# A change to a kernel

A Trainium2 kernel in Tile for eight cores. Each change is traced through the code before it is run; then its result is given, and at the end why.

## The inputs

From the reference program:

~~~python
D_MODEL = 1024
BATCH = 1
SEQ = 512
DEPTH = 1
PLE_DIM = 256
D_MIX = D_MODEL
HEAD_DIM = 64
RMS_EPS = 1e-6
CONV_W = D_MIX // 4
CONV_K = 3
NSA_HEADS = 6
NSA_KV_HEADS = 2
NSA_GROUP = NSA_HEADS // NSA_KV_HEADS
NSA_W = NSA_HEADS * HEAD_DIM
NSA_KV_W = NSA_KV_HEADS * HEAD_DIM
CMP_BLOCK = 32
CMP_STRIDE = 16
SLC_BLOCK = 64
SLC_TOPK = 16
WIN = 512
Q_BLOCK = 128
FORCE_SCORE = 1e4
DIL_PAIRS = ((128, 1), (512, 4), (2048, 16))
DIL_HEADS_PER_PAIR = 2
DIL_HEADS = DIL_HEADS_PER_PAIR * len(DIL_PAIRS)
DIL_W = DIL_HEADS * HEAD_DIM
DIL_BLOCK = 128
IN_SIZES = ((CONV_W,) * 4
            + (NSA_W,) + (NSA_KV_W,) * 6
            + (NSA_HEADS * 3, NSA_W)
            + (DIL_W,) * 4)
D_IN = sum(IN_SIZES)
kernel_name = "hymba_conv_nsa_dilated_hybrid"
_drawn_inputs = setup_float32
def setup_float32(seed: int = 0) -> dict:
    key = jax.random.key(0)
    ks = jax.random.split(key, 13)
    f32 = jnp.float32
    x = jax.random.normal(ks[0], (BATCH, SEQ, D_MODEL), f32)
    p = jax.random.normal(ks[1], (DEPTH, BATCH, SEQ, PLE_DIM), f32)
    norm_mix = 1.0 + 0.05 * jax.random.normal(ks[2], (DEPTH, D_MODEL), f32)
    w_in = jax.random.normal(ks[3], (DEPTH, D_MODEL, D_IN), f32) * D_MODEL ** -0.5
    conv_w = jax.random.normal(ks[4], (DEPTH, CONV_K, CONV_W), f32) * CONV_K ** -0.5
    conv_b = 0.02 * jax.random.normal(ks[5], (DEPTH, CONV_W), f32)
    cmp_pe = 0.5 * jax.random.normal(ks[6], (DEPTH, 2, CMP_BLOCK, HEAD_DIM), f32)
    cmp_w1 = jax.random.normal(ks[7], (DEPTH, 2, CMP_BLOCK * HEAD_DIM, HEAD_DIM), f32) * (CMP_BLOCK * HEAD_DIM) ** -0.5
    cmp_w2 = jax.random.normal(ks[8], (DEPTH, 2, HEAD_DIM, HEAD_DIM), f32) * HEAD_DIM ** -0.5
    w_out = jax.random.normal(ks[9], (DEPTH, D_MIX, D_MODEL), f32) * D_MIX ** -0.5
    w_ple_gate = jax.random.normal(ks[10], (DEPTH, D_MODEL, D_MODEL), f32) * D_MODEL ** -0.5
    w_ple_proj = jax.random.normal(ks[11], (DEPTH, PLE_DIM, D_MODEL), f32) * PLE_DIM ** -0.5
    norm_final = 1.0 + 0.05 * jax.random.normal(ks[12], (D_MODEL,), f32)
    return {"x": x, "p": p, "norm_mix": norm_mix, "w_in": w_in, "conv_w": conv_w,
            "conv_b": conv_b, "cmp_pe": cmp_pe, "cmp_w1": cmp_w1, "cmp_w2": cmp_w2,
            "w_out": w_out, "w_ple_gate": w_ple_gate, "w_ple_proj": w_ple_proj,
            "norm_final": norm_final}
def setup_float32(seed=0):
    import zlib
    import numpy as np
    out = dict(_drawn_inputs(seed))
    spreads = {}
    factors = {'conv_b': 8.0}
    for name, (base, spread) in spreads.items():
        noise = np.random.default_rng([zlib.crc32(name.encode()), seed]).standard_normal(out[name].shape)
        drawn = base * np.exp(spread * noise) if base else spread * noise
        out[name] = __import__('jax').numpy.asarray(drawn.astype(out[name].dtype))
    for name, factor in factors.items():
        out[name] = (out[name] * factor).astype(out[name].dtype)
    return out
def setup_inputs():
    return {k: jnp.asarray(v).astype(jnp.bfloat16) for k, v in setup_float32(0).items()}
~~~

## The kernel

This version passes the check below.

~~~python
import ml_dtypes
import numpy as np
from concourse import mybir, bass
BF = mybir.dt.bfloat16
F32 = mybir.dt.float32
I32 = mybir.dt.int32
AF = mybir.ActivationFunctionType
OP = mybir.AluOpType
AX = mybir.AxisListType
ET = mybir.EngineType
NEG = -1.0e30
ENGS = {ET.PE, ET.Activation, ET.DVE, ET.Pool}
EPS = 1e-6
GRP = [list(range(8))]
C_AB, C_AC, C_AH, C_AZ = 0, 256, 512, 768
C_NQ, C_KC, C_VC = 1024, 1408, 1536
C_KV = 1664
C_G, C_NZ = 2176, 2194
C_DQ, C_DK, C_DV, C_DZ = 2578, 2962, 3346, 3730
def input_shard_spec():
    return {"p": (None, None, ("core_a", "core_b", "hbm"), None)}
class Ctx:
    pass
def bc_mid(ap, n):
    return ap.unsqueeze(1).to_broadcast([ap.shape[0], n] + list(ap.shape[1:]))
def bc_last(ap, n):
    return ap.unsqueeze(len(ap.shape)).to_broadcast(list(ap.shape) + [n])
def silu_rows(c, pool, ps, rs, out, rows=slice(0, 128), nm="z"):
    nc = c.nc
    zh = pool.tile([128, 512], F32, name="zh", tag="zh", bufs=2)
    th = pool.tile([128, 512], F32, name="th", tag="th", bufs=2)
    nc.vector.scalar_tensor_tensor(zh[rows], ps, 0.5, rs, op0=OP.mult, op1=OP.mult)
    nc.scalar.activation(th[rows], zh[rows], AF.Tanh)
    if len(out.shape) == 3:
        v = lambda t: t[rows].rearrange("p (s t) -> p s t", s=8)
        nc.vector.scalar_tensor_tensor(out, v(th), 1.0, v(zh), op0=OP.add, op1=OP.mult)
    else:
        nc.vector.scalar_tensor_tensor(out, th[rows], 1.0, zh[rows], op0=OP.add, op1=OP.mult)
def proj_fm(c, psum, w, c0, m):
    nc = c.nc
    ps = psum.tile([128, 512], F32, name="pp", tag="pp", bufs=4)
    for k in range(8):
        nc.tensor.matmul(ps[0:m], lhsT=w[:, k, c0:c0 + m], rhs=c.xgv[:, k, :], start=(k == 0), stop=(k == 7))
    return ps
def warm(c, psum, n):
    if n:
        wu = psum.tile([128, 256], F32, name="wu", tag="T", bufs=2)
        for i in range(n):
            c.nc.tensor.matmul(wu[:], lhsT=c.ones[:], rhs=c.ones2[:], start=True, stop=True)
def prep(c, psum, pool, krows, w):
    nc = c.nc
    if krows is not None:
        c.ksc = pool.tile([128, 1], F32, name="ksc")
        nc.vector.memset(c.ksc[:], 1.0)
        nc.vector.memset(c.ksc[krows], 0.125)
    gp = psum.tile([128, 16], BF, name="gp", tag="T", bufs=2)
    nc.tensor.transpose(gp[:], c.gr[:], c.ident[0:16, 0:16])
    nc.vector.tensor_copy(c.g16[:], gp[:, 0:8])
    ss = psum.tile([128, 512], F32, name="ss", tag="pp", bufs=4)
    pp = psum.tile([128, 512], F32, name="pp", tag="pp", bufs=4)
    def xg(t0, t1):
        sl = slice(8 * t0, 8 * t1)
        nc.vector.tensor_tensor(c.xg[:, sl].rearrange("p (t k) -> p t k", k=8), c.xT[:, sl].rearrange("p (t k) -> p t k", k=8),
                                bc_mid(c.g16[:], t1 - t0), op=OP.mult)
    def sumsq(t0, t1):
        for k in range(8):
            nc.tensor.matmul(ss[:, t0:t1], lhsT=c.ones[:], rhs=c.sqv[:, k, t0:t1], start=(k == 0), stop=(k == 7))
    def proj(t0, t1):
        for k in range(8):
            nc.tensor.matmul(pp[:, t0:t1], lhsT=w[:, k, :], rhs=c.xgv[:, k, t0:t1], start=(k == 0), stop=(k == 7))
    for q in range(3):
        nc.scalar.activation(c.sq[:, 1024 * q:1024 * q + 1024], c.xT[:, 1024 * q:1024 * q + 1024], AF.Square)
    for q in range(3):
        xg(128 * q, 128 * q + 128)
    nc.vector.tensor_tensor(c.sq[:, 3072:4096], c.xT[:, 3072:4096], c.xT[:, 3072:4096], op=OP.mult)
    xg(384, 512)
    nc.vector.tensor_copy(c.gf32[:], gp[:, 8:16])
    warm(c, psum, 10)
    sumsq(0, 256)
    proj(0, 256)
    warm(c, psum, 4)
    sumsq(256, 384)
    sumsq(384, 512)
    proj(256, 512)
    c.rs = pool.tile([128, 512], F32, name="rs")
    ln = pool.tile([128, 512], F32, name="ln")
    nc.scalar.activation(ln[:], ss[:], AF.Ln, scale=1.0 / 1024.0, bias=c.eps[:])
    nc.scalar.activation(c.rs[:], ln[:], AF.Exp, scale=-0.5)
    nc.scalar.preload_act_table_set("exp_and_others")
    rsb = pool.tile([1, 512], BF, name="rsb")
    nc.gpsimd.tensor_copy(rsb[:], c.rs[0:1])
    c.rsb = rsb
    for n in range(8):
        nc.gpsimd.tensor_scalar(c.gfd[:, n], c.ident[:], c.gf32[:, n:n + 1], None, op0=OP.mult)
    return pp
def rstd_tok(c, psum, pool, perms):
    nc = c.nc
    n = len(perms)
    pt = psum.tile([128, 16], F32, name="rt", tag="T", bufs=2)
    for i, sl in enumerate(perms):
        nc.tensor.matmul(pt[:, i:i + 1], lhsT=c.rsb[0:1, sl], rhs=c.ones[0:1, 0:1], start=True, stop=True)
    rsT = pool.tile([128, n], F32, name="rsT")
    nc.vector.tensor_copy(rsT[:], pt[:, 0:n])
    return rsT
def s2_prefetch(c, S):
    nc = c.nc
    wo = c.ins["w_out"][0]
    nc.sync.dma_start(out=c.pr[:], in_=c.ins["p"][0, 0])
    nc.sync.dma_start(out=c.wp[:], in_=c.ins["w_ple_proj"][0].rearrange("(k p) n -> p k n", p=128))
    nc.sync.dma_start(out=c.wo[0:64, 2:4, :], in_=wo[640:768, :].rearrange("(j r) n -> r j n", j=2))
    nc.sync.dma_start(out=c.wo[64:128, 2:4, :], in_=wo[768:896, :].rearrange("(j r) n -> r j n", j=2))
    nc.sync.dma_start(out=c.wo[:, 6:8, :], in_=wo[0:256, :].rearrange("(j r) n -> r j n", j=2))
    nc.sync.dma_start(out=c.wo[0:64, 4:6, :], in_=wo[256:640, :].rearrange("(g r) n -> r g n", g=2)[128:192])
    nc.sync.dma_start(out=c.wo[64:128, 4:6, :], in_=wo[896:1024, :].rearrange("(j r) n -> r j n", j=2))
    nc.sync.dma_start(out=c.wo[:, 0:2, :], in_=wo[256:640, :].rearrange("(g r) n -> r g n", g=2)[0:128])
    wg = c.ins["w_ple_gate"][0].rearrange("(k p) n -> p k n", p=128)
    for q in range(4):
        nc.sync.dma_start(out=c.wg[:, 2 * q:2 * q + 2, :], in_=wg[:, 2 * q:2 * q + 2, :])
    nc.gpsimd.tensor_copy(c.xown[:], c.xTv[:, :, 64 * S:64 * S + 64])
def s2_pre(c, psum):
    nc = c.nc
    ptp = psum.tile([128, 128], BF, name="ptp", tag="T", bufs=2)
    for k in range(2):
        nc.tensor.transpose(ptp[:, 64 * k:64 * k + 64], c.pr[:, 128 * k:128 * k + 128], c.ident[0:64, 0:64])
    nc.vector.tensor_copy(c.pT[:], ptp[:].rearrange("p (k t) -> p k t", k=2))
    ppp = psum.tile([128, 8, 64], F32, name="ppp", tag="pp", bufs=4)
    for n in range(8):
        for k in range(2):
            nc.tensor.matmul(ppp[:, n], lhsT=c.wp[:, k, 128 * n:128 * n + 128], rhs=c.pT[:, k], start=(k == 0), stop=(k == 1))
    nc.scalar.activation(c.pph[:], ppp[:], AF.Copy, scale=0.5)
def role_A(c, S):
    g, b = S // 2, S % 2
    nc, tc, ins = c.nc, c.tc, c.ins
    win = ins["w_in"][0].rearrange("(k p) n -> p k n", p=128)
    with tc.sbuf_pool(name="a%d" % S, bufs=1) as pool, tc.psum_pool(name="aps%d" % S, bufs=1) as psum:
        w1 = pool.tile([128, 8, 128], BF, name="wA1")
        w2 = pool.tile([128, 8, 128], BF, name="wA2")
        w3 = pool.tile([128, 8, 128], BF, name="wA3")
        wv = pool.tile([128, 8, 73], BF, name="wAv")
        ks = C_KV + 256 * b + 64 * g
        q0 = C_NQ + 192 * g
        nc.scalar.dma_start(out=w2[:, :, 0:64], in_=win[:, :, ks:ks + 64])
        nc.scalar.dma_start(out=w2[:, :, 64:128], in_=win[:, :, q0 + 128:q0 + 192])
        nc.scalar.dma_start(out=w3[:], in_=win[:, :, q0:q0 + 128])
        nc.sync.dma_start(out=wv[:, :, 0:64], in_=win[:, :, ks + 128:ks + 192])
        nc.sync.dma_start(out=wv[:, :, 64:73], in_=win[:, :, C_G + 9 * g:C_G + 9 * g + 9])
        nc.sync.dma_start(out=w1[:, :, 0:64], in_=win[:, :, C_KC + 64 * g:C_KC + 64 * g + 64])
        nc.sync.dma_start(out=w1[:, :, 64:128], in_=win[:, :, C_VC + 64 * g:C_VC + 64 * g + 64])
        cw1 = pool.tile([128, 32, 64], BF, name="cw1")
        pen = pool.tile([32, 2, 64], BF, name="pen")
        nc.sync.dma_start(out=pen[:], in_=ins["cmp_pe"][0].rearrange("v l e -> l v e"))
        for kv in range(2):
            nc.sync.dma_start(out=cw1[64 * kv:64 * kv + 64], in_=ins["cmp_w1"][0, kv].rearrange("(l e) o -> e l o", e=64))
        cw2 = pool.tile([128, 128], BF, name="cw2")
        for h in range(2):
            nc.sync.dma_start(out=cw2[0:64, 64 * h:64 * h + 64], in_=ins["cmp_w2"][0, 0])
        nc.sync.dma_start(out=cw2[64:128, 0:64], in_=ins["cmp_w2"][0, 1])
        s2_prefetch(c, S)
        with tc.manual_schedule(engines=ENGS):
            nc.gpsimd.memset(c.E_out[64:128, :, 64:128], 0.0)
            nc.gpsimd.memset(c.E_out[:, :, 128:192], 0.0)
            cmask = pool.tile([128, 2, 32], F32, name="cmask")
            nc.gpsimd.memset(cmask[:], NEG)
            for ib in range(2):
                nc.gpsimd.affine_select(out=cmask[:, ib], in_=cmask[:, ib], pattern=[[16, 32]], compare_op=OP.is_ge,
                                        fill=0.0, base=30 - 128 * (2 * b + ib), channel_multiplier=-1)
            hk = c.zt[0:64, 1024:1056]
            hv = c.zt[:, 1056:1152].rearrange("p (h n) -> p h n", h=3)
            vz = c.zt[0:96, 1152:1344].rearrange("p (h n) -> p h n", h=3)
            p2 = prep(c, psum, pool, slice(0, 64), w2)
            rs = c.rs
            kq = pool.tile([128, 512], BF, name="kq")
            nc.vector.scalar_tensor_tensor(kq[:], p2[:], c.ksc[:], rs[:], op0=OP.mult, op1=OP.mult)
            k0, k1 = c.zt[:, 0:512], c.zt[:, 512:1024]
            nc.vector.tensor_copy(k1[64:128], kq[0:64])
            nc.vector.tensor_copy(k0[0:64], kq[0:64])
            p3 = proj_fm(c, psum, w3, 0, 128)
            q01 = pool.tile([128, 512], BF, name="q01")
            nc.vector.tensor_tensor(q01[:], p3[:], rs[:], op=OP.mult)
            V = pool.tile([128, 4, 64], BF, name="V")
            gt = pool.tile([128, 4, 9], F32, name="gt")
            hq = [(q01, k0), (q01, k1), (kq, k1)]
            own = [2 * b, 2 * b + 1]
            order = (3, 2, 1, 0)
            st = {}
            den = pool.tile([128, 4, 3], F32, name="den")
            def stage_S(i):
                n = 128 * (i + 1)
                P = {}
                for h in (2, 0, 1):
                    qt, kt = hq[h]
                    sp = psum.tile([128, 512], F32, name="S", tag="pp", bufs=4)
                    nc.tensor.matmul(sp[:, 0:n], lhsT=qt[:, 128 * i:128 * i + 128], rhs=kt[:, 0:n],
                                     start=True, stop=False)
                    nc.tensor.matmul(sp[:, n - 128:n], lhsT=c.ident[:], rhs=c.tri[:], start=False, stop=True)
                    nm = pool.tile([128, 1], F32, name="nm", tag="nm", bufs=6)
                    nc.vector.tensor_reduce(nm[:], sp[:, 0:n], axis=AX.X, op=OP.max, negate=True)
                    pr = pool.tile([128, 512], BF, name="pr", tag="pr", bufs=12)
                    nc.scalar.activation(pr[:, 0:n], sp[:, 0:n], AF.Exp, bias=nm[:], accum_out=den[:, i, h:h + 1])
                    P[h] = pr
                st[i] = P
            def stage_N(hi, lo):
                sc = pool.tile([128, 2, 3], F32, name="sc", tag="sc", bufs=2)
                nc.vector.reciprocal(sc[:], den[:, lo:hi + 1])
                gv = gt[:, lo:hi + 1].rearrange("p i (h b) -> p i h b", b=3)[:, :, :, 1 + b]
                nc.vector.tensor_tensor(sc[:], sc[:], gv, op=OP.mult)
                for i in (hi, lo):
                    n = 128 * (i + 1)
                    Ps = []
                    for h in range(3):
                        ps_ = pool.tile([128, 512], BF, name="ps", tag="ps", bufs=12)
                        nc.vector.tensor_scalar(ps_[:, 0:n], st[i][h][:, 0:n], sc[:, i - lo, h:h + 1], None, op0=OP.mult)
                        Ps.append(ps_)
                    st[i] = Ps
            def stage_T(i):
                n = 128 * (i + 1)
                out = []
                for h in range(3):
                    tp = psum.tile([128, 512], BF, name="T", tag="T" if h < 2 else "pp", bufs=2 if h < 2 else 4)
                    for j in range(i + 1):
                        nc.tensor.transpose(tp[:, 128 * j:128 * j + 128], st[i][h][:, 128 * j:128 * j + 128], c.ident[:])
                    pt = pool.tile([128, 512], BF, name="pt", tag="pt", bufs=12)
                    (nc.vector.tensor_copy if h == 0 else nc.scalar.copy)(pt[:, 0:n], tp[:, 0:n])
                    out.append(pt)
                st[i] = out
            def stage_O(i):
                o = psum.tile([128, 256], F32, name="O", tag="O", bufs=2)
                for h in range(3):
                    r0 = 64 if h == 1 else 0
                    dst = o[r0:r0 + 64, 0:128] if h < 2 else o[0:64, 128:256]
                    for j in range(i + 1):
                        nc.tensor.matmul(dst, lhsT=V[:, j], rhs=st[i][h][:, 128 * j:128 * j + 128],
                                         start=(j == 0), stop=(j == i and i not in own))
                    if i in own:
                        nc.tensor.matmul(dst, lhsT=vz[0:96, h], rhs=st["pcT"][0:96, (i - 2 * b) * 128:(i - 2 * b) * 128 + 128],
                                         start=False, stop=True)
                nc.vector.tensor_copy(c.E_out[:, 2 * i:2 * i + 2, 0:64], o[:, 0:128].rearrange("p (s t) -> p s t", s=2))
                nc.scalar.copy(c.E_out[0:64, 2 * i:2 * i + 2, 64:128], o[0:64, 128:256].rearrange("p (s t) -> p s t", s=2))
            KC = pool.tile([128, 16, 34], BF, name="KC")
            zc = pool.tile([128, 31], F32, name="czc")
            tcn = pool.tile([128, 31], F32, name="ctn")
            kc = pool.tile([128, 32], BF, name="kcm")
            SC = pool.tile([128, 2, 3, 32], F32, name="SC")
            SCf = SC[:].rearrange("p i h n -> p (i h) n")
            def cmp_proj():
                p1 = proj_fm(c, psum, w1, 0, 128)
                pp = psum.tile([128, 32], BF, name="peT", tag="T", bufs=2)
                nc.tensor.transpose(pp[:], pen[:].rearrange("l v e -> l (v e)"), c.ident[0:32, 0:32])
                nc.vector.tensor_tensor(KC[:, :, 1:33], p1[:].rearrange("p (n j) -> p j n", j=16),
                                        rs[:].rearrange("p (n j) -> p j n", j=16), op=OP.mult)
                nc.scalar.copy(KC[:, :, 0], pp[:, 0:16])
                nc.scalar.copy(KC[:, :, 33], pp[:, 16:32])
            def cmp_mm():
                for kv in range(2):
                    r = slice(64 * kv, 64 * kv + 64)
                    pc = psum.tile([128, 64], F32, name="pc%d" % kv, tag="O", bufs=2)
                    for l in range(32):
                        if l < 16:
                            nc.tensor.matmul(pc[r, 0:32], lhsT=cw1[r, l], rhs=KC[r, l, 0:32], start=(l == 0), stop=False, skip_group_check=True)
                        else:
                            nc.tensor.matmul(pc[r, 1:33], lhsT=cw1[r, l], rhs=KC[r, l - 16, 2:34], start=False, stop=(l == 31), skip_group_check=True)
                    st["pc%d" % kv] = pc
            def cmp_h():
                for kv in range(2):
                    r, pc = slice(64 * kv, 64 * kv + 64), st["pc%d" % kv]
                    nc.vector.tensor_scalar(zc[r], pc[r, 1:32], pc[r, 0:1], pc[r, 32:33], op0=OP.add, op1=OP.add)
                nc.scalar.activation(tcn[:], zc[:], AF.Tanh, scale=0.5)
                nc.vector.scalar_tensor_tensor(hk[:, 0:31], tcn[0:64], 1.0, zc[0:64], op0=OP.add, op1=OP.mult)
                nc.vector.scalar_tensor_tensor(hv[64:128, :, 0:31], bc_mid(tcn[64:128], 3), 1.0, bc_mid(zc[64:128], 3), op0=OP.add, op1=OP.mult)
            def cmp_kv():
                pk = psum.tile([128, 32], F32, name="pk", tag="O", bufs=2)
                nc.tensor.matmul(pk[:], lhsT=cw2[0:64], rhs=hk, start=True, stop=True)
                nc.scalar.activation(kc[:], pk[:], AF.Copy, scale=0.0625)
                pvc = psum.tile([128, 64], F32, name="pvc", tag="O", bufs=2)
                nc.tensor.matmul(pvc[0:96], lhsT=hv[64:128].rearrange("p h n -> p (h n)"), rhs=cw2[64:128, 0:64], start=True, stop=True)
                for h in range(3):
                    nc.scalar.activation(vz[32 * h:32 * h + 32, h], pvc[32 * h:32 * h + 32], AF.Copy, scale=0.5)
            def cmp_S():
                sa = psum.tile([128, 2, 32], F32, name="sa", tag="O", bufs=2)
                sb = psum.tile([128, 2, 2, 32], F32, name="sb", tag="O", bufs=2)
                for ib in range(2):
                    i = 2 * b + ib
                    nc.tensor.matmul(sa[:, ib], lhsT=q01[0:64, 128 * i:128 * i + 128], rhs=kc[0:64], start=True, stop=True)
                for ib in range(2):
                    i = 2 * b + ib
                    nc.tensor.matmul(sb[:, ib, 0], lhsT=q01[64:128, 128 * i:128 * i + 128], rhs=kc[64:128], start=True, stop=True)
                    nc.tensor.matmul(sb[:, ib, 1], lhsT=kq[64:128, 128 * i:128 * i + 128], rhs=kc[64:128], start=True, stop=True)
                nc.vector.tensor_tensor(SC[:, :, 0], sa[:], cmask[:], op=OP.add)
                nc.vector.tensor_tensor(SC[:, :, 1:3], sb[:], cmask[:].unsqueeze(2).to_broadcast([128, 2, 2, 32]), op=OP.add)
                mx = pool.tile([128, 6], F32, name="cmx")
                nc.vector.tensor_reduce(mx[:], SCf, axis=AX.X, op=OP.max)
                nc.vector.tensor_scalar(mx[:], mx[:], -1.0e28, None, op0=OP.max)
                nc.vector.tensor_tensor(SCf, SCf, bc_last(mx[:], 32), op=OP.subtract)
                st["PC"] = PC = pool.tile([128, 6, 32], F32, name="PC")
                nc.scalar.activation(PC[:], SCf, AF.Exp)
            def cmp_N():
                PC = st["PC"]
                dn = pool.tile([128, 6], F32, name="cdn")
                nc.vector.tensor_reduce(dn[:], PC[:], axis=AX.X, op=OP.add)
                nc.vector.tensor_scalar(dn[:], dn[:], 1.0e-30, None, op0=OP.max)
                nc.vector.reciprocal(dn[:], dn[:])
                nc.vector.tensor_tensor(dn[:].rearrange("p (i h) -> p i h", h=3), dn[:].rearrange("p (i h) -> p i h", h=3),
                                        gt[:, 2 * b:2 * b + 2].rearrange("p i (h b) -> p i h b", b=3)[:, :, :, 0], op=OP.mult)
                st["PCb"] = PCb = pool.tile([128, 6, 32], BF, name="PCb")
                nc.vector.tensor_tensor(PCb[:], PC[:], bc_last(dn[:], 32), op=OP.mult)
            def cmp_T():
                PCb = st["PCb"]
                tpc = psum.tile([128, 256], BF, name="tpc", tag="T", bufs=2)
                for ib in range(2):
                    nc.tensor.transpose(tpc[0:96, 128 * ib:128 * ib + 128], PCb[:, 3 * ib:3 * ib + 3].rearrange("p h n -> p (h n)"), c.ident[:])
                pcT = pool.tile([96, 256], BF, name="pcT")
                nc.vector.tensor_copy(pcT[:], tpc[0:96])
                st["pcT"] = pcT
            def stage_V():
                rsT = rstd_tok(c, psum, pool, [slice(128 * i, 128 * i + 128) for i in range(4)])
                pv = psum.tile([128, 4, 73], F32, name="pv", tag="O", bufs=2)
                for i in range(4):
                    for k in range(8):
                        nc.tensor.matmul(pv[:, i], lhsT=c.xgv[:, k, 128 * i:128 * i + 128], rhs=wv[:, k, :],
                                         start=(k == 0), stop=(k == 7))
                nc.vector.tensor_tensor(gt[:], pv[:, :, 64:73], bc_last(rsT[:], 9), op=OP.mult)
                nc.vector.tensor_tensor(V[:], pv[:, :, 0:64], bc_last(rsT[:], 64), op=OP.mult)
                nc.scalar.activation(gt[:], gt[:], AF.Tanh, scale=0.5)
            stage_S(3)
            stage_V()
            stage_S(2)
            nc.vector.tensor_scalar(gt[:], gt[:], 0.5, 0.5, op0=OP.mult, op1=OP.add)
            cmp_proj()
            stage_S(1)
            cmp_mm()
            cmp_h()
            stage_S(0)
            stage_N(3, 2)
            cmp_kv()
            stage_T(3)
            cmp_S()
            stage_N(1, 0)
            stage_T(2)
            cmp_N()
            stage_T(1)
            if b == 0:
                stage_O(3)
            stage_T(0)
            s2_pre(c, psum)
            if b == 0:
                stage_O(2)
                cmp_T()
                stage_O(1)
                stage_O(0)
            else:
                stage_O(1)
                cmp_T()
                stage_O(0)
                stage_O(3)
                stage_O(2)
def role_C(c, S):
    j = S - 4
    nc, tc, ins = c.nc, c.tc, c.ins
    win = ins["w_in"][0].rearrange("(k p) n -> p k n", p=128)
    def hc(base, p):
        o = base + 64 * (2 * p + j)
        return win[:, :, o:o + 64]
    with tc.sbuf_pool(name="c%d" % S, bufs=1) as pool, tc.psum_pool(name="cps%d" % S, bufs=1) as psum:
        wqk = [pool.tile([128, 8, 128], BF, name="wqk%d" % p) for p in range(3)]
        wv = pool.tile([128, 8, 192], BF, name="wv")
        a, cl, col = np.arange(128)[:, None, None], np.arange(4)[None, :, None], np.arange(256)[None, None, :]
        d = 4 * (a % 32) + cl
        bad = np.where(col < 128, (col < d) | (a < 32), col - 128 > d)
        q, k = np.arange(128)[:, None], np.arange(128)[None, :]
        masks = np.concatenate([np.where(bad, NEG, 0.0).reshape(128, 1024), np.where((k > q) | ((q - k) % 4 != 0), NEG, 0.0)], axis=1)
        mdram = nc.inline_tensor(masks.astype(ml_dtypes.bfloat16), name="masks%d" % S)
        mB = pool.tile([128, 1152], BF, name="mB")
        m4 = mB[:, 1024:1152]
        mBv = mB[:, 0:1024].rearrange("p (c n) -> p c n", c=4)
        wz = pool.tile([128, 8, 128], BF, name="wz")
        for p in range(3):
            eng = nc.sync if p else nc.scalar
            eng.dma_start(out=wqk[p][:, :, 0:64], in_=hc(C_DQ, p))
            eng.dma_start(out=wqk[p][:, :, 64:128], in_=hc(C_DK, p))
        nc.sync.dma_start(out=mB[:], in_=mdram[:, :])
        for p in range(3):
            nc.sync.dma_start(out=wv[:, :, 64 * p:64 * p + 64], in_=hc(C_DV, p))
        for p in range(2):
            nc.sync.dma_start(out=wz[:, :, 64 * p:64 * p + 64], in_=hc(C_DZ, p))
        s2_prefetch(c, S)
        with tc.manual_schedule(engines=ENGS):
            zq = c.zt[:, 0:2048].rearrange("p (c g a) -> p c g a", c=4, g=4)
            nc.gpsimd.memset(c.E_out[0:64, :, 64:128], 0.0)
            nc.gpsimd.memset(c.E_out[:, :, 128:192], 0.0)
            p0 = prep(c, psum, pool, slice(64, 128), wqk[0])
            rs = c.rs
            k0 = c.zt[:, 2048:2560]
            qk = [None] + [(c.zt[:, o:o + 512], c.zt[:, o + 512:o + 1024]) for o in (2560, 3584)]
            perm = lambda ap: ap.rearrange("p (c a) -> p a c", c=4)
            nat = lambda ap: ap.rearrange("p (a c) -> p a c", c=4)
            nm = pool.tile([128, 3, 4], F32, name="cnm")
            den = pool.tile([128, 3, 4], F32, name="cden")
            P0 = pool.tile([128, 4, 256], BF, name="P0")
            P12 = pool.tile([128, 2, 4, 128], BF, name="P12")
            def qk_evac(pi, ps):
                q, k = qk[pi]
                nc.vector.tensor_tensor(perm(q[0:64]), nat(ps[0:64]), nat(rs[0:64]), op=OP.mult)
                nc.vector.scalar_tensor_tensor(perm(k[0:64]), nat(ps[64:128]), 0.125, nat(rs[64:128]), op0=OP.mult, op1=OP.mult)
            def S12(pi):
                q, k = qk[pi]
                mm = c.tri[:] if pi == 1 else m4
                sp = psum.tile([128, 4, 128], F32, name="S12", tag="pp", bufs=4)
                for cc in range(4):
                    cs = slice(128 * cc, 128 * cc + 128)
                    nc.tensor.matmul(sp[:, cc], lhsT=q[:, cs], rhs=k[:, cs], start=True, stop=False)
                    nc.tensor.matmul(sp[:, cc], lhsT=c.ident[:], rhs=mm, start=False, stop=True)
                nc.vector.tensor_reduce(nm[:, pi], sp[:], axis=AX.X, op=OP.max, negate=True)
                for cc in range(4):
                    nc.scalar.activation(P12[:, pi - 1, cc], sp[:, cc], AF.Exp, bias=nm[:, pi, cc:cc + 1], accum_out=den[:, pi, cc:cc + 1])
            for ag in range(4):
                src = p0[0:64, 128 * ag:128 * ag + 128].rearrange("p (a c) -> p c a", c=4)
                r_ = rs[0:64, 128 * ag:128 * ag + 128].rearrange("p (a c) -> p c a", c=4)
                nc.vector.tensor_tensor(zq[0:64, :, ag, 32 * ag:32 * ag + 32], src, r_, op=OP.mult)
            nc.vector.scalar_tensor_tensor(k0[0:64], p0[64:128], 0.125, rs[64:128], op0=OP.mult, op1=OP.mult)
            p1 = proj_fm(c, psum, wqk[1], 0, 128)
            qk_evac(1, p1)
            for cc in range(4):
                sp = psum.tile([128, 256], F32, name="S0", tag="pp", bufs=4)
                nc.tensor.matmul(sp[:], lhsT=c.ident[:], rhs=mBv[:, cc], start=True, stop=False)
                nc.tensor.matmul(sp[:, 128:256], lhsT=zq[:, cc, 0], rhs=k0[:, 0:128], start=False, stop=False)
                for ag in range(1, 4):
                    nc.tensor.matmul(sp[:], lhsT=zq[:, cc, ag], rhs=k0[:, 128 * ag - 128:128 * ag + 128], start=False, stop=(ag == 3))
                nc.vector.tensor_reduce(nm[:, 0, cc:cc + 1], sp[:], axis=AX.X, op=OP.max, negate=True)
                nc.scalar.activation(P0[:, cc], sp[:], AF.Exp, bias=nm[:, 0, cc:cc + 1], accum_out=den[:, 0, cc:cc + 1])
            p2 = proj_fm(c, psum, wqk[2], 0, 128)
            qk_evac(2, p2)
            S12(1)
            sl = [slice(128 * i, 128 * i + 128) for i in range(4)] + [bass.DynSlice(i, 128, step=4) for i in range(4)]
            rsT = rstd_tok(c, psum, pool, sl)
            pva = psum.tile([128, 4, 64], F32, name="pva", tag="pp", bufs=4)
            for i in range(4):
                for k in range(8):
                    nc.tensor.matmul(pva[:, i], lhsT=c.xgv[:, k, 128 * i:128 * i + 128], rhs=wv[:, k, 0:64], start=(k == 0), stop=(k == 7))
            S12(2)
            V0 = pool.tile([128, 4, 64], BF, name="V0")
            nc.vector.tensor_tensor(V0[:], pva[:], bc_last(rsT[:, 0:4], 64), op=OP.mult)
            pvb = psum.tile([128, 4, 128], F32, name="pvb", tag="pp", bufs=4)
            for i in range(4):
                for k in range(8):
                    nc.tensor.matmul(pvb[:, i], lhsT=c.xgv[:, k, bass.DynSlice(i, 128, step=4)], rhs=wv[:, k, 64:192], start=(k == 0), stop=(k == 7))
            M = pool.tile([128, 4], F32, name="cM")
            nc.vector.tensor_tensor(M[:], nm[:, 0], nm[:, 1], op=OP.min)
            nc.vector.tensor_tensor(M[:], M[:], nm[:, 2], op=OP.min)
            e = pool.tile([128, 3, 4], F32, name="ce")
            nc.vector.tensor_tensor(e[:], bc_mid(M[:], 3), nm[:], op=OP.subtract)
            nc.scalar.activation(e[:], e[:], AF.Exp)
            V12 = pool.tile([128, 4, 128], BF, name="V12")
            nc.vector.tensor_tensor(V12[:], pvb[:], bc_last(rsT[:, 4:8], 128), op=OP.mult)
            pz = proj_fm(c, psum, wz, 0, 128)
            nc.vector.tensor_tensor(den[:], den[:], e[:], op=OP.mult)
            tot = pool.tile([128, 4], F32, name="ctot")
            nc.vector.tensor_tensor(tot[:], den[:, 0], den[:, 1], op=OP.add)
            nc.vector.tensor_tensor(tot[:], tot[:], den[:, 2], op=OP.add)
            nc.vector.reciprocal(tot[:], tot[:])
            nc.vector.tensor_tensor(e[:], e[:], bc_mid(tot[:], 3), op=OP.mult)
            Q0 = pool.tile([128, 4, 256], BF, name="Q0")
            Q12 = pool.tile([128, 2, 4, 128], BF, name="Q12")
            for cc in range(4):
                nc.vector.tensor_scalar(Q0[:, cc], P0[:, cc], e[:, 0, cc:cc + 1], None, op0=OP.mult)
            for pi in range(2):
                for cc in range(4):
                    nc.vector.tensor_scalar(Q12[:, pi, cc], P12[:, pi, cc], e[:, 1 + pi, cc:cc + 1], None, op0=OP.mult)
            szA = pool.tile([128, 512], BF, name="szA")
            silu_rows(c, pool, pz[:], rs[:], szA[:])
            PT0 = pool.tile([128, 2, 4, 128], BF, name="PT0")
            PT12 = pool.tile([128, 2, 512], BF, name="PT12")
            def tr0(s):
                tp = psum.tile([128, 512], BF, name="T", tag="T", bufs=2)
                for cc in range(4):
                    nc.tensor.transpose(tp[:, 128 * cc:128 * cc + 128], Q0[:, cc, 128 * s:128 * s + 128], c.ident[:])
                (nc.vector.tensor_copy if s else nc.scalar.copy)(PT0[:, s], tp[:].rearrange("p (c a) -> p c a", c=4))
            def tr12(pi):
                tp = psum.tile([128, 512], BF, name="T", tag="T", bufs=2)
                for cc in range(4):
                    nc.tensor.transpose(tp[:, 128 * cc:128 * cc + 128], Q12[:, pi, cc], c.ident[:])
                (nc.vector.tensor_copy if pi else nc.scalar.copy)(PT12[:, pi], tp[:])
            tr12(0)
            tr0(1)
            tr0(0)
            tr12(1)
            o01 = psum.tile([128, 512], F32, name="o01", tag="O", bufs=2)
            o2 = psum.tile([128, 512], F32, name="o2", tag="O", bufs=2)
            ov = o01[0:64].rearrange("p (c a) -> p c a", c=4)
            for cc in range(4):
                cs = slice(128 * cc, 128 * cc + 128)
                nc.tensor.matmul(o01[64:128, cs], lhsT=V12[:, cc, 0:64], rhs=PT12[:, 0, cs], start=True, stop=True)
            for ag in range(4):
                a = slice(32 * ag, 32 * ag + 32)
                if ag > 0:
                    nc.tensor.matmul(ov[:, :, a], lhsT=V0[:, ag - 1], rhs=PT0[:, 0, :, a], start=True, stop=False)
                nc.tensor.matmul(ov[:, :, a], lhsT=V0[:, ag], rhs=PT0[:, 1, :, a], start=(ag == 0), stop=True)
            for cc in range(4):
                cs = slice(128 * cc, 128 * cc + 128)
                nc.tensor.matmul(o2[64:128, cs], lhsT=V12[:, cc, 64:128], rhs=PT12[:, 1, cs], start=True, stop=True)
            dst = lambda rr, m0: c.E_out[rr, :, m0:m0 + 64].rearrange("p s (a c) -> p c s a", c=4)
            src = lambda o_, rr: o_[rr].rearrange("p (c s a) -> p c s a", c=4, s=8)
            zv = szA[:].rearrange("p (s a c) -> p c s a", s=8, c=4)
            al = slice(0, 128)
            for cc in range(4):
                nc.vector.tensor_tensor(dst(al, 0)[:, cc], src(o01, al)[:, cc], zv[:, cc], op=OP.mult)
                nc.scalar.copy(dst(slice(64, 128), 64)[:, cc], src(o2, slice(64, 128))[:, cc])
            s2_pre(c, psum)
def role_D(c, S):
    j = S - 6
    nc, tc, ins = c.nc, c.tc, c.ins
    win = ins["w_in"][0].rearrange("(k p) n -> p k n", p=128)
    with tc.sbuf_pool(name="d%d" % S, bufs=1) as pool, tc.psum_pool(name="dps%d" % S, bufs=1) as psum:
        ws = []
        for nm_, base in (("ac", C_AC + 128 * j), ("ah", C_AH + 128 * j), ("az", C_AZ + 128 * j), ("ab", C_AB + 128 * j), ("z", C_NZ + 192 * j)):
            t = pool.tile([128, 8, 128], BF, name="w" + nm_)
            ws.append(t)
            (nc.scalar if nm_ in ("ac", "ah") else nc.sync).dma_start(out=t[:], in_=win[:, :, base:base + 128])
        wz2 = pool.tile([128, 8, 128], BF, name="wz2")
        z2, z3 = C_NZ + 192 * j + 128, C_DZ + 64 * (4 + j)
        nc.sync.dma_start(out=wz2[:, :, 0:64], in_=win[:, :, z2:z2 + 64])
        nc.sync.dma_start(out=wz2[:, :, 64:128], in_=win[:, :, z3:z3 + 64])
        cvr = pool.tile([4, 128], BF, name="cvr")
        nc.sync.dma_start(out=cvr[0:3], in_=ins["conv_w"][0][:, 128 * j:128 * j + 128])
        nc.sync.dma_start(out=cvr[3:4], in_=ins["conv_b"][:, 128 * j:128 * j + 128])
        s2_prefetch(c, S)
        with tc.manual_schedule(engines=ENGS):
            u = pool.tile([128, 514], F32, name="u")
            nc.gpsimd.memset(u[:, 0:2], 0.0)
            pac = prep(c, psum, pool, None, ws[0])
            rs = c.rs
            ac = pool.tile([128, 512], F32, name="ac")
            nc.vector.tensor_tensor(ac[:], pac[:], rs[:], op=OP.mult)
            pah = proj_fm(c, psum, ws[1], 0, 128)
            ah = pool.tile([128, 512], F32, name="ah")
            nc.vector.tensor_tensor(ah[:], pah[:], rs[:], op=OP.mult)
            nc.vector.tensor_tensor(u[:, 2:514], ac[:], ah[:], op=OP.mult)
            paz = proj_fm(c, psum, ws[2], 0, 128)
            sz = pool.tile([128, 512], F32, name="sz")
            silu_rows(c, pool, paz[:], rs[:], sz[:])
            pab = proj_fm(c, psum, ws[3], 0, 128)
            ab = pool.tile([128, 512], F32, name="ab")
            nc.vector.tensor_tensor(ab[:], pab[:], rs[:], op=OP.mult)
            nc.gpsimd.tensor_tensor(ab[:], ab[:], sz[:], op=OP.mult)
            pz = proj_fm(c, psum, ws[4], 0, 128)
            silu_rows(c, pool, pz[:], rs[:], c.E_out[:, :, 0:64])
            pcv = psum.tile([128, 4], BF, name="pcv", tag="T", bufs=2)
            nc.tensor.transpose(pcv[:], cvr[:], c.ident[0:4, 0:4])
            cv = pool.tile([128, 4], F32, name="cv")
            nc.vector.tensor_copy(cv[:], pcv[:])
            y = pool.tile([128, 512], F32, name="y")
            nc.vector.tensor_scalar(y[:], u[:, 0:512], cv[:, 0:1], cv[:, 3:4], op0=OP.mult, op1=OP.add)
            nc.vector.scalar_tensor_tensor(y[:], u[:, 1:513], cv[:, 1:2], y[:], op0=OP.mult, op1=OP.add)
            nc.vector.scalar_tensor_tensor(y[:], u[:, 2:514], cv[:, 2:3], y[:], op0=OP.mult, op1=OP.add)
            pz2 = proj_fm(c, psum, wz2, 0, 128)
            nc.vector.tensor_tensor(c.E_out[:, :, 64:128], y[:].rearrange("p (s t) -> p s t", s=8), ab[:].rearrange("p (s t) -> p s t", s=8), op=OP.mult)
            silu_rows(c, pool, pz2[:], rs[:], c.E_out[:, :, 128:192])
            s2_pre(c, psum)
def kernel(tc, ins, outs):
    nc = tc.nc
    c = Ctx()
    c.nc, c.tc, c.ins = nc, tc, ins
    out = outs[0]
    pid = nc.partition_id()
    with tc.sbuf_pool(name="common", bufs=1) as pool:
        c.xT = pool.tile([128, 4096], BF, name="xT")
        c.xg = pool.tile([128, 4096], BF, name="xg")
        c.sq = pool.tile([128, 4096], BF, name="sq")
        c.xTv, c.xgv, c.sqv = [t[:].rearrange("p (t k) -> p k t", k=8) for t in (c.xT, c.xg, c.sq)]
        c.gr = pool.tile([16, 128], BF, name="gr")
        c.g16 = pool.tile([128, 8], BF, name="g16")
        c.gf32 = pool.tile([128, 8], F32, name="gf32")
        c.gfd = pool.tile([128, 8, 128], BF, name="gfd")
        xv = ins["x"][0].rearrange("t (k p) -> (t k) p", p=128)
        for q in range(4):
            nc.sync.dma_start(out=c.xT[:, 1024 * q:1024 * q + 1024], in_=xv[1024 * q:1024 * q + 1024], transpose=True)
        nc.scalar.preload_act_table_set("natural_log_exp_and_others")
        nc.gpsimd.dma_start(out=c.gr[0:8], in_=ins["norm_mix"][0].rearrange("(k p) -> k p", p=128))
        nc.gpsimd.dma_start(out=c.gr[8:16], in_=ins["norm_final"].rearrange("(k p) -> k p", p=128))
        c.pr = pool.tile([64, 256], BF, name="pr")
        c.pT = pool.tile([128, 2, 64], BF, name="pT")
        c.pph = pool.tile([128, 8, 64], BF, name="pph")
        c.wo = pool.tile([128, 8, 1024], BF, name="wo")
        c.wg = pool.tile([128, 8, 1024], BF, name="wg")
        c.wp = pool.tile([128, 2, 1024], BF, name="wp")
        c.xown = pool.tile([128, 8, 64], BF, name="xown")
        c.E_out = pool.tile([128, 8, 192], BF, name="E_out")
        E_in = pool.tile([128, 8, 192], BF, name="E_in")
        c.ident = pool.tile([128, 128], BF, name="ident")
        c.tri = pool.tile([128, 128], BF, name="tri")
        c.ones2 = pool.tile([128, 256], BF, name="ones2")
        c.ones = c.ones2[:, 0:128]
        c.one32 = pool.tile([1, 1], F32, name="one32")
        c.eps = pool.tile([128, 1], F32, name="eps")
        nc.vector.memset(c.ones2[:], 1.0)
        nc.vector.memset(c.one32[:], 1.0)
        nc.vector.memset(c.eps[:], EPS)
        zt = pool.tile([128, 2304], F32, name="zt")
        nc.vector.memset(zt[:], 0.0)
        c.zt = zt[:].bitcast(BF)
        nc.gpsimd.memset(c.ident[:], 1.0)
        nc.gpsimd.affine_select(out=c.ident[:], in_=c.ident[:], pattern=[[-1, 128]], compare_op=OP.is_equal, fill=0.0, base=0, channel_multiplier=1)
        nc.gpsimd.memset(c.tri[:], NEG)
        nc.gpsimd.affine_select(out=c.tri[:], in_=c.tri[:], pattern=[[1, 128]], compare_op=OP.is_ge, fill=0.0, base=-1, channel_multiplier=-1)
        with tc.psum_pool(name="ps0", bufs=1) as ps0:
            w0 = ps0.tile([128, 256], F32, name="w0")
            for n in range(16):
                nc.tensor.matmul(w0[:], lhsT=c.ones[:], rhs=c.ones2[:], start=True, stop=True)
        for arm in tc.Switch(7 - pid, 8):
            S = 7 - arm
            if S < 4:
                role_A(c, S)
            elif S < 6:
                role_C(c, S)
            else:
                role_D(c, S)
        with tc.psum_pool(name="ps2", bufs=1) as ps2, tc.sbuf_pool(name="s2", bufs=1) as sp, \
                tc.manual_schedule(engines={ET.PE, ET.Activation, ET.DVE}):
            phs = [ps2.tile([128, 4, 64], F32, name="ph%d" % hf) for hf in range(2)]
            for n in range(8):
                nc.tensor.matmul(phs[n // 4][:, n % 4], lhsT=c.ident[:], rhs=c.xown[:, n], start=(n % 4 == 0), stop=False, skip_group_check=True)
            pt3 = ps2.tile([128, 512], F32, name="pt3")
            ss3 = ps2.tile([128, 1], F32, name="ss3")
            for n in range(36):
                nc.tensor.matmul(pt3[:, 0:64], lhsT=c.ones[:], rhs=c.ones[:, 0:64], start=True, stop=True)
            with tc.collective(replica_groups=GRP, shared_outs=[E_in[:]], sems=1) as cc:
                (recv,) = cc.sems
                inc = cc.remote_dma_broadcast_einops(E_in[:], c.E_out[:], remote_sem=recv, rearrange="R p S f -> S p R f")
                cc.wait_inc(recv, inc, acquire=[E_in[:]])
            Ev = E_in[:].rearrange("p r (m t) -> p r m t", m=3)
            t0 = sp.tile([128, 2, 2, 64], BF, name="t0")
            cm1 = sp.tile([128, 2, 64], BF, name="cm1")
            h01 = sp.tile([128, 2, 64], BF, name="h01")
            nc.vector.tensor_tensor(t0[:], Ev[:, 0:4:2, 0:2], Ev[:, 1:4:2, 0:2], op=OP.add)
            nc.vector.tensor_tensor(cm1[64:128], Ev[64:128, 4:6, 1], Ev[64:128, 6:8, 2], op=OP.mult)
            nc.vector.tensor_tensor(cm1[0:64], t0[0:64, :, 1], Ev[0:64, 6:8, 2], op=OP.mult)
            nc.vector.tensor_tensor(h01[:], t0[:, :, 0], Ev[:, 6:8, 0], op=OP.mult)
            ys = [h01[:, 0], h01[:, 1], Ev[:, 4, 0], Ev[:, 5, 0], cm1[:, 0], cm1[:, 1], Ev[:, 6, 1], Ev[:, 7, 1]]
            def wo_mm(hf, ks, last):
                for k in ks:
                    for n in range(4 * hf, 4 * hf + 4):
                        nc.tensor.matmul(phs[hf][:, n - 4 * hf], lhsT=c.wo[:, k, 128 * n:128 * n + 128], rhs=ys[k], start=False,
                                         stop=(last and k == ks[-1]), skip_group_check=True)
            wo_mm(0, (2, 3, 6, 7), False)
            wo_mm(1, (2, 3, 6, 7), False)
            wo_mm(0, (4, 5, 0, 1), True)
            wo_mm(1, (4, 5, 0, 1), True)
            h2b = sp.tile([128, 8, 64], BF, name="h2b")
            nc.scalar.copy(h2b[:, 0:4], phs[0][:])
            nc.vector.tensor_copy(h2b[:, 4:8], phs[1][:])
            h3 = sp.tile([128, 8, 64], BF, name="h3")
            sq3 = sp.tile([128, 8, 64], BF, name="sq3")
            th = sp.tile([128, 8, 64], BF, name="th2")
            pgs = [ps2.tile([128, 2, 64], F32, name="pg%d" % q) for q in range(4)]
            for kh in range(2):
                for q in range(4):
                    for i in range(2):
                        n = 2 * q + i
                        for k in range(4 * kh, 4 * kh + 4):
                            nc.tensor.matmul(pgs[q][:, i], lhsT=c.wg[:, k, 128 * n:128 * n + 128], rhs=h2b[:, k],
                                             start=(k == 0 and i == 0), stop=(k == 7), skip_group_check=True)
            for q in range(4):
                nc.scalar.activation(th[:, 2 * q:2 * q + 2], pgs[q][:], AF.Tanh, scale=0.5)
            nc.scalar.preload_act_table_set("natural_log_exp_and_others")
            def g1(q):
                s = slice(2 * q, 2 * q + 2)
                nc.vector.scalar_tensor_tensor(th[:, s], th[:, s], 1.0, c.pph[:, s], op0=OP.add, op1=OP.mult)
            def g2(q):
                s = slice(2 * q, 2 * q + 2)
                nc.vector.tensor_tensor(h3[:, s], th[:, s], phs[q // 2][:, 2 * (q % 2):2 * (q % 2) + 2], op=OP.add)
                for i in range(2):
                    n = 2 * q + i
                    hf = n // 4
                    nc.tensor.matmul(pt3[64 * hf:64 * hf + 64, 128 * (n % 4):128 * (n % 4) + 128], lhsT=h3[:, n], rhs=c.gfd[:, n], start=True, stop=True)
            g1(0)
            g1(1)
            g2(0)
            g1(2)
            g2(1)
            g1(3)
            g2(2)
            nc.vector.tensor_tensor(sq3[:, 0:4], h3[:, 0:4], h3[:, 0:4], op=OP.mult)
            g2(3)
            nc.vector.tensor_tensor(sq3[:, 4:8], h3[:, 4:8], h3[:, 4:8], op=OP.mult)
            for hf in range(2):
                for n in range(8):
                    nc.tensor.matmul(ss3[64 * hf:64 * hf + 64], lhsT=sq3[:, n], rhs=c.ones[:, 0:1], start=(n == 0), stop=(n == 7))
            r3 = sp.tile([128, 1], F32, name="r3")
            nc.scalar.activation(r3[:], ss3[:], AF.Ln, scale=1.0 / 1024.0, bias=c.eps[:])
            nc.scalar.activation(r3[:], r3[:], AF.Exp, scale=-0.5)
            F_out = sp.tile([128, 512], BF, name="F_out")
            F_in = sp.tile([128, 8, 512], BF, name="F_in")
            nc.vector.tensor_scalar(F_out[:, 0:256], pt3[:, 0:256], r3[:], None, op0=OP.mult)
            nc.scalar.activation(F_out[:, 256:512], pt3[:, 256:512], AF.Copy, scale=r3[:])
            with tc.collective(replica_groups=GRP, shared_outs=[F_in[:]], sems=1) as cc:
                (recv,) = cc.sems
                inc = cc.remote_dma_broadcast_einops(F_in[:], F_out[:], remote_sem=recv, repeat="R p f -> S p R f")
                cc.wait_inc(recv, inc, acquire=[F_in[:]])
            ov = out[0].rearrange("(r t) (h n) -> h t r n", r=8, h=2)
            nc.sync.dma_start(out=ov[0], in_=F_in[0:64])
            nc.scalar.dma_start(out=ov[1], in_=F_in[64:128])
~~~

## The check

Each version is built for the chip and then run in the instruction-level simulator with its race detector on. The run must end, and the outputs must be finite and agree with the reference within bounds. A version can fail by a data race, a semaphore race, a deadlock, NaN or inf, wrong values, a read of memory that it has not written, or a refusal by the build. The simulator fills memory that was never written with NaN and refuses most reads of bytes that still belong to an earlier tile. Tile gives a tile its slot at its first write; tiles of one tag take their slots in the order in which the code first writes them, while other ready work may be reordered; a deadlock over slots is found when the kernel is built. The race detector takes semaphore waits and drains, with what follows from them, as order. Queue order serves between TensorE's matmuls and transposes, except in the row-tile case below; on another engine it does not order a compute instruction's write after an earlier compute instruction's read, whatever the distance. It also counts as data races, when nothing orders them, two engines on one PSUM bank and 32-partition quadrant, reads included; two matmuls from different row tiles of one tiling mode into one bank and quadrant; and two Pool instructions in which different Q7 cores both read or both write the same 16 partitions, the cores being counted from each operand's start partition. A wait on an engine's compute instruction covers its earlier compute instructions. Most reads of SBUF or PSUM bytes last written under another tensor's name are refused, padding included.

## Change 1, to the kernel above

~~~diff
--- before.py
+++ after.py
@@ -77,11 +77,8 @@
     nc.vector.tensor_copy(c.gf32[:], gp[:, 8:16])
     warm(c, psum, 10)
     sumsq(0, 256)
-    proj(0, 256)
-    warm(c, psum, 4)
-    sumsq(256, 384)
-    sumsq(384, 512)
-    proj(256, 512)
+    sumsq(256, 512)
+    proj(0, 512)
     c.rs = pool.tile([128, 512], F32, name="rs")
     ln = pool.tile([128, 512], F32, name="ln")
     nc.scalar.activation(ln[:], ss[:], AF.Ln, scale=1.0 / 1024.0, bias=c.eps[:])
@@ -159,7 +156,7 @@
         with tc.manual_schedule(engines=ENGS):
             nc.gpsimd.memset(c.E_out[64:128, :, 64:128], 0.0)
             nc.gpsimd.memset(c.E_out[:, :, 128:192], 0.0)
-            cmask = pool.tile([128, 2, 32], F32, name="cmask")
+            cmask = pool.tile([128, 2, 32], BF, name="cmask")
             nc.gpsimd.memset(cmask[:], NEG)
             for ib in range(2):
                 nc.gpsimd.affine_select(out=cmask[:, ib], in_=cmask[:, ib], pattern=[[16, 32]], compare_op=OP.is_ge,
@@ -234,7 +231,7 @@
                     if i in own:
                         nc.tensor.matmul(dst, lhsT=vz[0:96, h], rhs=st["pcT"][0:96, (i - 2 * b) * 128:(i - 2 * b) * 128 + 128],
                                          start=False, stop=True)
-                nc.vector.tensor_copy(c.E_out[:, 2 * i:2 * i + 2, 0:64], o[:, 0:128].rearrange("p (s t) -> p s t", s=2))
+                (nc.scalar.copy if i in own else nc.vector.tensor_copy)(c.E_out[:, 2 * i:2 * i + 2, 0:64], o[:, 0:128].rearrange("p (s t) -> p s t", s=2))
                 nc.scalar.copy(c.E_out[0:64, 2 * i:2 * i + 2, 64:128], o[0:64, 128:256].rearrange("p (s t) -> p s t", s=2))
             KC = pool.tile([128, 16, 34], BF, name="KC")
             zc = pool.tile([128, 31], F32, name="czc")
@@ -270,27 +267,24 @@
             def cmp_kv():
                 pk = psum.tile([128, 32], F32, name="pk", tag="O", bufs=2)
                 nc.tensor.matmul(pk[:], lhsT=cw2[0:64], rhs=hk, start=True, stop=True)
-                nc.scalar.activation(kc[:], pk[:], AF.Copy, scale=0.0625)
+                nc.vector.tensor_scalar(kc[:], pk[:], 0.0625, None, op0=OP.mult)
                 pvc = psum.tile([128, 64], F32, name="pvc", tag="O", bufs=2)
                 nc.tensor.matmul(pvc[0:96], lhsT=hv[64:128].rearrange("p h n -> p (h n)"), rhs=cw2[64:128, 0:64], start=True, stop=True)
                 for h in range(3):
                     nc.scalar.activation(vz[32 * h:32 * h + 32, h], pvc[32 * h:32 * h + 32], AF.Copy, scale=0.5)
             def cmp_S():
-                sa = psum.tile([128, 2, 32], F32, name="sa", tag="O", bufs=2)
-                sb = psum.tile([128, 2, 2, 32], F32, name="sb", tag="O", bufs=2)
-                for ib in range(2):
-                    i = 2 * b + ib
-                    nc.tensor.matmul(sa[:, ib], lhsT=q01[0:64, 128 * i:128 * i + 128], rhs=kc[0:64], start=True, stop=True)
-                for ib in range(2):
-                    i = 2 * b + ib
-                    nc.tensor.matmul(sb[:, ib, 0], lhsT=q01[64:128, 128 * i:128 * i + 128], rhs=kc[64:128], start=True, stop=True)
-                    nc.tensor.matmul(sb[:, ib, 1], lhsT=kq[64:128, 128 * i:128 * i + 128], rhs=kc[64:128], start=True, stop=True)
-                nc.vector.tensor_tensor(SC[:, :, 0], sa[:], cmask[:], op=OP.add)
-                nc.vector.tensor_tensor(SC[:, :, 1:3], sb[:], cmask[:].unsqueeze(2).to_broadcast([128, 2, 2, 32]), op=OP.add)
+                sa = psum.tile([128, 2, 3, 32], F32, name="sa", tag="O", bufs=2)
+                nc.tensor.matmul(sa[:], lhsT=c.ident[:], rhs=cmask[:].unsqueeze(2).to_broadcast([128, 2, 3, 32]), start=True, stop=False, skip_group_check=True)
+                for h, (qt, r0) in enumerate(((q01, 0), (q01, 64), (kq, 64))):
+                    for ib in range(2):
+                        i = 2 * b + ib
+                        nc.tensor.matmul(sa[:, ib, h], lhsT=qt[r0:r0 + 64, 128 * i:128 * i + 128], rhs=kc[r0:r0 + 64], start=False,
+                                         stop=True, skip_group_check=True)
+                saf = sa[:].rearrange("p i h n -> p (i h) n")
                 mx = pool.tile([128, 6], F32, name="cmx")
-                nc.vector.tensor_reduce(mx[:], SCf, axis=AX.X, op=OP.max)
+                nc.vector.tensor_reduce(mx[:], saf, axis=AX.X, op=OP.max)
                 nc.vector.tensor_scalar(mx[:], mx[:], -1.0e28, None, op0=OP.max)
-                nc.vector.tensor_tensor(SCf, SCf, bc_last(mx[:], 32), op=OP.subtract)
+                nc.vector.tensor_tensor(SCf, saf, bc_last(mx[:], 32), op=OP.subtract)
                 st["PC"] = PC = pool.tile([128, 6, 32], F32, name="PC")
                 nc.scalar.activation(PC[:], SCf, AF.Exp)
             def cmp_N():
@@ -309,7 +303,7 @@
                 for ib in range(2):
                     nc.tensor.transpose(tpc[0:96, 128 * ib:128 * ib + 128], PCb[:, 3 * ib:3 * ib + 3].rearrange("p h n -> p (h n)"), c.ident[:])
                 pcT = pool.tile([96, 256], BF, name="pcT")
-                nc.vector.tensor_copy(pcT[:], tpc[0:96])
+                nc.scalar.copy(pcT[:], tpc[0:96])
                 st["pcT"] = pcT
             def stage_V():
                 rsT = rstd_tok(c, psum, pool, [slice(128 * i, 128 * i + 128) for i in range(4)])
@@ -330,29 +324,22 @@
             cmp_mm()
             cmp_h()
             stage_S(0)
+            cmp_kv()
+            cmp_S()
             stage_N(3, 2)
-            cmp_kv()
             stage_T(3)
-            cmp_S()
             stage_N(1, 0)
             stage_T(2)
             cmp_N()
             stage_T(1)
-            if b == 0:
-                stage_O(3)
+            rest = [i for i in (3, 2, 1, 0) if i not in own]
+            stage_O(rest[0])
             stage_T(0)
             s2_pre(c, psum)
-            if b == 0:
-                stage_O(2)
-                cmp_T()
-                stage_O(1)
-                stage_O(0)
-            else:
-                stage_O(1)
-                cmp_T()
-                stage_O(0)
-                stage_O(3)
-                stage_O(2)
+            stage_O(rest[1])
+            cmp_T()
+            stage_O(own[1])
+            stage_O(own[0])
 def role_C(c, S):
     j = S - 4
     nc, tc, ins = c.nc, c.tc, c.ins
~~~

### Trace

1. Hunks in order.
(a) `prep`: `sumsq` in two halves, one `proj(0, 512)`, the second `warm` gone; banks `ss`, `pp`; used by all roles.
(b) `cmask` becomes BF.
(c) `stage_O`: the copy into `c.E_out[:, .., 0:64]` goes to ScalarE for `i in own`.
(d) `cmp_kv`: `kc` evacuated by VectorE instead of ScalarE.
(e) `cmp_S`: `sa` [128,2,3,32] in one bank replaces `sa` and `sb`; the mask is put in by an identity matmul; six score matmuls accumulate on it.
(f) `cmp_T`: `pcT` copied by ScalarE.
(g) Order: `cmp_kv`, `cmp_S` before `stage_N(3, 2)`; the output stages follow `rest`, then `own`.

2. Hunk (a). `sumsq(256, 512)` runs k = 0..7 with `start=(k == 0)` on columns 256..511 of `ss`. Its start clears the written-bits of the whole bank, but not the data, as the Trainium skill's page "PSUM — Partial Sum Buffer" states. Columns 0..255 finished with k=7 of `sumsq(0, 256)`, and nothing accumulates on them later, so their sums stay. `proj(0, 512)` writes 512 fp32 = 2048 bytes, one bank, one group. Its inputs `c.xgv[:, k, 0:512]` are covered by `xg` for 0..384 and 384..512, all issued earlier in the code. The removed `wu` tile takes only a slot of tag "T", and no reader depended on it. All these matmuls have K=128. Nothing fails here.

3. Hunk (b). `nc.gpsimd.memset(cmask[:], NEG)` and two `affine_select` calls write all 2x32 columns in place. Is -1.0e30 representable in bf16? It has the exponent range of fp32, so the value is rounded but finite. `c.tri` is already bf16 with NEG. The only reader of `cmask` is now the identity matmul: dtype BF with BF `c.ident`. Each output is one NEG or 0 times 1.0 plus products with 0.0, all finite. No NaN comes from it.

4. Hunk (c). ScalarE reads PSUM `o[:, 0:128]` and writes SBUF E_out. The next line is also on ScalarE and reads the same bank, so for own i there is only one reading engine. For the others VectorE and ScalarE both read bank `o`; these lines are unchanged in kind, and Tile serializes two engines on the same bank within a tensor. The Pool memset covers columns 64:128 on rows 64:128 and 128:192, disjoint from 0:64. Legal and ordered.

5. Hunk (d). `nc.vector.tensor_scalar(kc[:], pk[:], 0.0625, ...)`: one PSUM input, SBUF output, an immediate. `pk` [128,32] is fully written by one matmul, with `cw2[0:64]` giving 128 output rows, so `kc` rows 0..63 and 64..127 both hold the key. `kc` is complete before the score matmuls through Tile's dependency. It closes.

6. Hunk (e), size and bits. `sa` is 2*3*32 = 192 fp32 = 768 bytes, inside one bank. The broadcast operand is [128,2,1,32] stretched to [128,2,3,32], 192 columns, below 512. The mask matmul has `start=True`, which clears the bank and then sets bits on all 192 columns; the six following have `start=False` and add. Arithmetically each entry becomes mask plus score, matching the old `SC`. The `reduce` and subtract read `saf`, one PSUM input each, with the clamp of `mx` at -1.0e28 between them; a fully masked row gives exp of about -1e30, which is 0. `cmp_N` clamps the zero sum. The values agree.

7. Hunk (e), row tiles. Which rows of the array does each score matmul use? The loop runs by hand:
h=0: `q01[0:64, ...]`, `kc[0:64]`, ib=0 then ib=1, K=64 starting at partition 0, the row tile at 0; outputs columns 0..31 and 96..127 of `sa`.
h=1: `q01[64:128, ...]`, `kc[64:128]`, ib=0 then 1, the row tile at 64; outputs columns 32..63 and 128..159.
h=2: `kq[64:128, ...]`, the row tile at 64; columns 64..95 and 160..191.
All write M=128 partitions, so all four quadrants of the same bank. The row position comes from where the operands start in SBUF, by the skill's TensorE page.

8. Is h=0, ib=1 ordered before h=1, ib=0? Between them stands no instruction at all, and both are on TensorE. Queue order serves between TensorE instructions except across row tiles, and this pair is 64-row tiles at 0 and 64 of one tiling mode. The skill's PSUM page says that two TensorE writes from different row tiles of one mode into one bank and quadrant collide, with an error or silently wrong sums. Disjoint columns do not help, as the rule is per bank and quadrant.

9. Could Tile put a semaphore between them? Two TensorE instructions get queue order only under Tile, and each row tile is to have its own PSUM tile. The removed lines did that: `sa` held only rows 0:64, `sb` only rows 64:128. The identity matmul before them has K=128, another tiling mode, so it does not count. Nothing printed orders the pair from step 8. It occurs on arms S=0..3, both values of b.

10. Hunk (f). `pcT` [96,256] is copied from `tpc[0:96]`, rows that the two transposes wrote. ScalarE may read bf16 PSUM. Its reader in `stage_O` takes rows 0:96 only. It closes.

11. Hunk (g), slots. Tag "O" first-write order is pv, pc0, pc1, pk, pvc, sa, then four `o`. `pk` needs pv's and pc's slots back: `cmp_h` reads pc0 and pc1 earlier in the code, and `sa` needs `pk` freed by the VectorE copy, which stands earlier too. `sa` is freed by the subtract before any `o`. For b=0, `rest` = [3,2] and `own` = [0,1]: order O(3), O(2), cmp_T, O(1), O(0). For b=1, `rest` = [1,0]: O(1) after `stage_T(1)`, O(0) after `stage_T(0)`, then cmp_T, O(3), O(2). Each `st[i]` and `st["pcT"]` exists before use, and `pt` has 12 buffers for 12 tiles. No cycle appears.

12. `cmp_S` runs before `stage_N(3, 2)`, but its inputs `q01`, `kq`, `kc`, `cmask` are all written earlier. `cmp_N` uses `gt` after its 0.5/0.5 scaling. No unwritten read.

13. Weighing: the values, slots, operand legality and written bytes hold in every hunk. The one fault is step 8: score matmuls from row tiles 0 and 64 into the same bank and quadrants of `sa` with nothing between them, on every schedule since they are adjacent on one queue. The forecast is that the detector reports a PSUM data race in role A.

Verdict before the run: it fails with a data race (chance of passing: 4 in 100).

### Result

The version failed with a data race.

~~~text
concourse.bass_interp.WorkerRaceCondition: Worker process crashed during simulation: 1 (exit code 1), 2 (exit code 1), 3 (exit code 1), 4 (exit code 1)
Worker 1 raised bass_rust.PsumBankConflict: PSUM bank conflict (core 0): PE WRITE(sa_3386) and the earlier PE WRITE(sa_3386) both use PSUM bank 7, partitions 0-31, and nothing orders them: the earlier instruction is PE instruction #394 and engine PE is only synchronized with PE instructions through #386. PSUM collision: two Tensor Engine matmuls from different row tiles (stationary operands at SBUF partitions 0 and 64, tiling mode 64x128) write the same PSUM bank quadrant (partitions 0-127 and 0-127) without ordering. The PE array runs different row tiles of one tiling mode concurrently; on tr [cut]
Prior Instruction I-3389 :  PE Matmult out=[dt.float32@sa_3386_set+96:[[192, 128], [1, 32]]] in=[dt.bfloat16@kcm_3163_set:[[32, 64], [1, 32]], dt.bfloat16@q01_3155_set+128:[[512, 64], [1, 128]]] start_tensor_calc=False stop_tensor_calc=True tile_size=(64, 128) tile_position=(0, 0) ldweights=False  layer=timed_kernel
Current Instruction I-3390 :  PE Matmult out=[dt.float32@sa_3386_set+32:[[192, 128], [1, 32]]] in=[dt.bfloat16@kcm_3163_set+2048:[[32, 64], [1, 32]], dt.bfloat16@q01_3155_set+32768:[[512, 64], [1, 128]]] start_tensor_calc=False stop_tensor_calc=True tile_size=(64, 128) tile_position=(64, 0) ldweights=False  update:S[PE_88]+=4 layer=timed_kernel
Prior Instruction Traceback:
File "kernel.py", line 598, in kernel
role_A(c, S)
File "kernel.py", line 328, in role_A
cmp_S()
File "kernel.py", line 281, in cmp_S
nc.tensor.matmul(sa[:, ib, h], lhsT=qt[r0:r0 + 64, 128 * i:128 * i + 128], rhs=kc[r0:r0 + 64], start=False,
~~~

## Trying a fix

Step 8 found this fault: I-3389 is h=0, ib=1 (row tile 0, offset 96) and I-3390 is h=1, ib=0 (row tile 64, offset 32), both writing `sa` in bank 7. Full-height K=128 score matmuls with zero-padded keys keep the single bank.

~~~diff
--- before.py
+++ after.py
@@ -237,5 +237,5 @@
             zc = pool.tile([128, 31], F32, name="czc")
             tcn = pool.tile([128, 31], F32, name="ctn")
-            kc = pool.tile([128, 32], BF, name="kcm")
+            kc0, kc1 = c.zt[:, 1344:1376], c.zt[:, 1376:1408]
             SC = pool.tile([128, 2, 3, 32], F32, name="SC")
             SCf = SC[:].rearrange("p i h n -> p (i h) n")
@@ -268,5 +268,6 @@
                 pk = psum.tile([128, 32], F32, name="pk", tag="O", bufs=2)
                 nc.tensor.matmul(pk[:], lhsT=cw2[0:64], rhs=hk, start=True, stop=True)
-                nc.vector.tensor_scalar(kc[:], pk[:], 0.0625, None, op0=OP.mult)
+                nc.vector.tensor_scalar(kc0[0:64], pk[0:64], 0.0625, None, op0=OP.mult)
+                nc.vector.tensor_scalar(kc1[64:128], pk[64:128], 0.0625, None, op0=OP.mult)
                 pvc = psum.tile([128, 64], F32, name="pvc", tag="O", bufs=2)
                 nc.tensor.matmul(pvc[0:96], lhsT=hv[64:128].rearrange("p h n -> p (h n)"), rhs=cw2[64:128, 0:64], start=True, stop=True)
@@ -276,8 +277,8 @@
                 sa = psum.tile([128, 2, 3, 32], F32, name="sa", tag="O", bufs=2)
                 nc.tensor.matmul(sa[:], lhsT=c.ident[:], rhs=cmask[:].unsqueeze(2).to_broadcast([128, 2, 3, 32]), start=True, stop=False, skip_group_check=True)
-                for h, (qt, r0) in enumerate(((q01, 0), (q01, 64), (kq, 64))):
+                for h, (qt, kt) in enumerate(((q01, kc0), (q01, kc1), (kq, kc1))):
                     for ib in range(2):
                         i = 2 * b + ib
-                        nc.tensor.matmul(sa[:, ib, h], lhsT=qt[r0:r0 + 64, 128 * i:128 * i + 128], rhs=kc[r0:r0 + 64], start=False,
+                        nc.tensor.matmul(sa[:, ib, h], lhsT=qt[:, 128 * i:128 * i + 128], rhs=kt, start=False,
                                          stop=True, skip_group_check=True)
                 saf = sa[:].rearrange("p i h n -> p (i h) n")
~~~

All seven writes to `sa` now use K=128, so queue order serves. Columns 1344 to 1407 of `c.zt` follow `vz`, are unused in role A and were zeroed before the switch; the unwritten halves add finite values times zero, including the keys in rows 0 to 63 of `kq`. No tile or PSUM slot is added. The remaining risk is a later fault that the stop hid, chiefly in the reordered output stages. Chance of passing: 88 in 100.

The patched version passed the check.

The pass confirms that full-height score matmuls may share `sa`, and that the lines it keeps held no second fault that the simulator finds; the patched version was not run on a chip. The patch cures the fault. It gives up the two 64-row tiles, which could overlap, and the single copy into `kc`; the single bank and the folded mask stay. No hunk was tested alone.

## Why change 1 failed

The Trainium skill's PSUM page decides the case: matmuls from different row tiles of one tiling mode may not write one bank and quadrant unordered, and disjoint columns do not excuse it. Before the change separate tiles protected these lines, `sa` for rows 0:64 and `sb` for rows 64:128.

A chip would be harmed too: the skill page reports error 1004 measured at 4 or more fp32 columns per matmul, and these write 32. This kernel on a chip: not run.

The trace in hindsight. Step 8 decided it, on the operands listed in step 7, and step 9 gave correctly what the removed `sa` and `sb` had protected. The failing run settles whether anything unprinted ordered the pair: nothing did. The patched version leaves the other changed lines as they are, and its pass supports the closings of steps 2 to 4, 6 and 10 to 12 in the simulator. It replaces the single copy into `kc` of step 5 by two half copies, still on VectorE, so that line was not itself run to a pass. The trace named no second fault, and none appeared.

To carry over. When matmuls from separate PSUM tiles are merged into one bank, list each one's K and operand start partition. Matmuls from different row tiles of one tiling mode, such as 64-row operands at partitions 0 and 64, that write the same bank and quadrant need an ordering beyond queue order, separate banks or a common row tile, even with disjoint columns.
